# A change to a kernel

A Trainium2 kernel in raw Bass. Each change is traced through the code before it is run; then its result is given, and at the end why.

## The inputs

From the reference program:

~~~python
D_MODEL = 1024
BATCH = 1
SEQ = 256
DEPTH = 2
N_MEM = 256
D_FF = 2816
EPS = 1e-6
GLA_HEADS = 4
GLA_DK = D_MODEL // 2 // GLA_HEADS
GLA_DV = D_MODEL // GLA_HEADS
GLA_GATE_RANK = 16
GLA_GATE_TAU = 16.0
GLA_CHUNK = 64
MLA_HEADS = 8
MLA_Q_RANK = 384
MLA_KV_RANK = 256
MLA_NOPE = 128
MLA_ROPE = 64
MLA_DV = 128
ROPE_BASE = 10000.0
Q_BLOCK = 128
MEM_HEADS = 4
MEM_DH = 128
MEM_Q_WIDTH = MEM_HEADS * MEM_DH
MIX_WIDTH = D_MODEL + MEM_Q_WIDTH
GLA_WIDTHS = (GLA_HEADS * GLA_DK, GLA_HEADS * GLA_DK, GLA_HEADS * GLA_DV,
              GLA_GATE_RANK, GLA_HEADS * GLA_DV, MEM_Q_WIDTH)
GLA_IN = sum(GLA_WIDTHS)
GLA_SPLITS = tuple(int(c) for c in np.cumsum(GLA_WIDTHS)[:-1])
MLA_WIDTHS = (MLA_Q_RANK, MLA_KV_RANK, MLA_ROPE, MEM_Q_WIDTH)
MLA_IN = sum(MLA_WIDTHS)
MLA_SPLITS = tuple(int(c) for c in np.cumsum(MLA_WIDTHS)[:-1])
N_GLA = (DEPTH + 1) // 2
N_MLA = DEPTH // 2
DEPTH_2 = 1
D_MIX = D_MODEL
D_LRU = D_MIX // 2
LRU_HEADS = 8
CONV_WIDTH = 4
LRU_C = 8.0
def setup_inputs(seed=0):
    out = dict(first_inputs(seed))
    for name, value in second_inputs(seed + 1).items():
        if name != "x":
            out[name + "_2"] = value
    return out
def setup_inputs(seed=0):
    import zlib
    import numpy as np
    out = dict(_drawn_inputs(seed))
    spreads = {}
    factors = {'ffn1_norm': 3.083,
     'ffn2_norm': 3.936,
     'mem_norm': 7.709,
     'memq_norm': 8.0,
     'memk_norm': 8.0,
     'gla_out_norm': 4.093,
     'mla_q_norm': 8.0,
     'mla_kv_norm': 8.0,
     'mla_qn_norm': 8.0,
     'mla_qr_norm': 8.0,
     'mla_kn_norm': 8.0,
     'mla_kr_norm': 8.0,
     'norm1_g_2': 4.01,
     'conv_b_2': 3.542,
     'lru_ba_f_2': 29.041,
     'lru_bx_f_2': 27.014,
     'lru_ba_b_2': 33.028,
     'lru_bx_b_2': 21.443,
     'norm2_g_2': 4.974,
     'normf_g_2': 22.856}
    for name, (base, spread) in spreads.items():
        noise = np.random.default_rng([zlib.crc32(name.encode()), seed]).standard_normal(out[name].shape)
        drawn = base * np.exp(spread * noise) if base else spread * noise
        out[name] = __import__('jax').numpy.asarray(drawn.astype(out[name].dtype))
    for name, factor in factors.items():
        out[name] = (out[name] * factor).astype(out[name].dtype)
    return out
~~~

## The kernel

This version passes the check below. Parts that the changes do not touch are left out, as marked.

~~~python
from contextlib import ExitStack
import concourse.bass as bass
from concourse import mybir
import numpy as np
ALU = mybir.AluOpType
ACT = mybir.ActivationFunctionType
AX = mybir.AxisListType
F32 = mybir.dt.float32
F32R = mybir.dt.float32r
BF16 = mybir.dt.bfloat16
I32 = mybir.dt.int32
P = 128
D = 1024
KD = D // P
T = 256
# ... lines 16 to 18 left out
HALF = 512
# ... lines 20 to 23 left out
GH, GDK, GDV, GRANK, GC = 4, 128, 256, 16, 64
# ... lines 25 to 34 left out
NE, CAP, FE = 16, 32, 2048
# ... lines 36 to 39 left out
SLOT = 2048
# ... lines 41 to 50 left out
NVA = _pack([("ffn1", 16), ("ffn2", 16), ("mix", 16), ("mem", 16), ("norm1", 8), ("norm2", 8), ("gla_b", 4),
             ("memq", 2), ("memk", 2), ("mlaq", 3), ("mlakv", 2), ("qn", 1), ("kn", 1), ("kr", 1), ("qr", 1),
             ("conv_w", 16), ("conv_b", 4)])
NVB = _pack([("ba_f", 4), ("ba_b", 4), ("bx_f", 4), ("bx_b", 4), ("lam_f", 4), ("lam_b", 4)])
C_ID, C_ONES, C_BLK, C_ROT, C_CAUSAL, C_GMASK, C_IOTA, C_PIDX, C_EPS, C_MEAN, C_SEL, C_PART = 0, 128, 256, 384, 512, 640, 768, 800, 801, 802, 930, 947
NCONST = 979
# ... lines 57 to 94 left out
def program(nc, A, out):
    ctx = ExitStack()
    with ctx:
        def sem(name):
            return ctx.enter_context(nc.semaphore(name))
        def place(name, n):
            at = -(-nc.sbuf_base // 32) * 32
            return ctx.enter_context(nc.sbuf_tensor(name, [P, n], F32)), at
        ARENA = 18304
        bulk, bulk_at = place("bulk", 10 * SLOT + ARENA)
        keep, keep_at = place("keep", 52736 - 10 * SLOT - ARENA)
# ... lines 106 to 120 left out
        memhat = words(KD * T).rearrange("p (k t) -> p k t", k=KD)
        memT = words(KD * T).rearrange("p (k t) -> p k t", k=KD)
        cst = words(NCONST)
        ident, ones = cst[:, C_ID:C_ID + P], cst[:, C_ONES:C_ONES + P]
        blk, rotm = cst[:, C_BLK:C_BLK + P], cst[:, C_ROT:C_ROT + P]
        causal, gmask = cst[:, C_CAUSAL:C_CAUSAL + P], cst[:, C_GMASK:C_GMASK + P].bitcast(I32)
        mean = cst[:, C_MEAN:C_MEAN + P]
        iota, pidx, epsc = cst[:, C_IOTA:C_IOTA + CAP], cst[:, C_PIDX:C_PIDX + 1], cst[:, C_EPS:C_EPS + 1]
        vec = words(NVA + NVB)
        lam8 = words(8)
        small = words(256)
# ... lines 132 to 136 left out
        rcol = small[:, 28:30]
        rounded = {}
        def hi(ap):
            n = 1
            for d in ap.shape[1:]:
                n *= d
            at = (bulk_at if ap.tensor.name == bulk.name else keep_at) + 4 * ap.offset
            key = (at, n)
            if key not in rounded:
                rounded[key] = nc.alloc_sbuf_tensor_at(f"part{at}", [P, n], F32R, offset=at)
            return bass.AP(rounded[key], 0, [[n, P]] + [list(d) for d in ap.ap[1:]])
        def as32(ap):
            return hi(ap).bitcast(F32)
        zero_bf = ctx.enter_context(nc.sbuf_tensor("zero_bf", [1, HALF], BF16))
        def vcol(name, i=0):
            base = VROW[name] + (NVA if name in ("ba_f", "bx_f", "lam_f", "ba_b", "bx_b", "lam_b") else 0)
            return vec[:, base + i:base + i + 1]
        ps = ctx.enter_context(nc.psum_tensor("ps", [P, 8, HALF], F32))
        def bank(b):
            return ps[:, b, :]
        ybank = ps[:, 4:8, :].rearrange("p (t h) n -> p t h n", t=TT)
        def yT(k):
            return ps[:, 4 + k // 2, (k % 2) * T:(k % 2 + 1) * T]
        def slot(s):
            return wall[:, s * SLOT:(s + 1) * SLOT]
# ... lines 162 to 165 left out
        def wide(b):
            w = (1, 2, None, 8, 7, 4, 6, 3, 0, 5)[b]
            if w is None:
                return keep[:, 2 * KD * T:4 * KD * T]
            return bulk[:, 2 * w * SLOT:2 * (w + 1) * SLOT]
        ident_loaded = sem("ident_loaded")
        const_loaded = sem("const_loaded")
# ... lines 173 to 178 stand in the diff
        alpha_loaded = sem("alpha_loaded")
        gout_loaded = sem("gout_loaded")
        rope_loaded = sem("rope_loaded")
        four_loaded = sem("four_loaded")
        router_loaded = sem("router_loaded")
# ... lines 184 to 189 left out
        gu_hi = sem("gu_hi")
        dn_hi = sem("dn_hi")
        gu_split = sem("gu_split")
# ... lines 193 to 218 left out
        rsum_done = sem("rsum_done")
# ... lines 220 to 228 left out
        xnT_act = sem("xnT_act")
# ... lines 230 to 233 left out
        zero_ready = sem("zero_ready")
# ... lines 235 to 304 left out
        def out_of(name):
            _, _, eng, n = where[name]
            return (act_out if eng == "act" else dve_out), n
        def tbank(name):
            return bank(where[name][1])
# ... lines 310 to 531 left out
        def w_hi(f, b, i):
            return view((9232, 0)[1 - b if f == 3 else b] + i * SLOT, SLOT)
# ... lines 534 to 547 left out
        alow_w = view(17664, KD * GRANK).rearrange("p (k c) -> p k c", k=KD)
# ... lines 549 to 574 left out
        xe = flat(memhat)[:, 3 * HALF:3 * HALF + KD * CAP].rearrange("p (k s) -> p k s", k=KD)
        eout = flat(xT)[:, 0:2 * HALF].rearrange("p (h n) -> p h n", h=2)
        E0 = 8 * SLOT
# ... lines 578 to 586 left out
        rw = cst[:, C_BLK:C_BLK + 2 * P].rearrange("p (k e) -> p k e", k=KD)
        sel, mean_part = cst[:, C_SEL:C_SEL + NE + 1], cst[:, C_PART:C_PART + CAP]
        normf = flat(memT)[:, D:2 * D]
        gain2 = small[:, 240:240 + KD]
        mhalf = small[:, 248:248 + TT]
        mem_rows = slot(8).rearrange("p (t d) -> p t d", t=TT)
# ... lines 593 to 609 left out
        def _(sp):
            def w8(w, c0, n):
                return w.rearrange("(k p) n -> p k n", p=P)[:, :, c0:c0 + n]
            def gu_loads(f, c, b):
                L, second = f // 2, f % 2
                wg, wu = [A[f"ffn{second + 1}_w_{n}"][L] for n in ("gate", "up")]
                after(sp, gu_used, f, c)
                if f % 2 and isinstance(c, int) and c == 1:
                    sp.wait_ge(wout_used, (3, CAT // 2 + 3)[f // 2])
                for i, w in enumerate((wg, wu)):
                    src = w.rearrange("(k p) n -> p k n", p=P)[:, :, bass.ds(c * CW, CW)]
                    landing = gate0_loaded if isinstance(c, int) and f == c == i == 0 else gu_ready[b]
                    sp.dma_start(slot(3 * b + i).rearrange("p (k n) -> p k n", k=KD), src).then_inc(landing, 16)
            def dn_load(f, c, b):
                wd = A[f"ffn{f % 2 + 1}_w_down"][f // 2]
                after(sp, dn_used, f, c)
                if f % 2 and isinstance(c, int) and c == 1:
                    sp.wait_ge(wout_used, (CAT // 2, CAT)[f // 2])
                src = wd.rearrange("(j p) n -> p j n", p=P)[:, bass.ds(c * 2, 2), :]
                sp.dma_start(slot(3 * b + 2).rearrange("p (j n) -> p j n", j=2), src).then_inc(dn_ready[b], 16)
            def ffn_chunk(f, c, b):
                gu_loads(f, c, b)
                dn_load(f, c, b)
            def ffn_loads(f):
# ... lines 634 to 639 stand in the diff
                    dn_load(0, 1, 1 - p)
                else:
                    ffn_chunk(f, 0, p)
                    ffn_chunk(f, 1, 1 - p)
                with sp.Fori(1, N_ODD) as i:
                    ffn_chunk(f, 2 * i, p)
                    ffn_chunk(f, 2 * i + 1, 1 - p)
                ffn_chunk(f, NCH - 1, p)
            def mix_loads(n0, n1):
                for n in range(n0, n1):
# ... lines 650 to 653 left out
                    if n >= MIX_SLOTS:
                        mix_slot_free(sp, n - MIX_SLOTS)
                    s = mslot(key)
                    if what.startswith("memkv"):
                        dst, src = s.rearrange("p (k n) -> p k n", k=KD), w8(A["mem_w_kv"][int(what[-1])], i * CW, CW)
                    elif what == "gla":
                        dst, src = s.rearrange("p (k n) -> p k n", k=KD), w8(A["gla_w_in"][0], i, CW)
                    elif what == "mla":
                        dst, src = s.rearrange("p (k n) -> p k n", k=KD)[:, :, 0:i[1]], w8(A["mla_w_in"][0], i[0], i[1])
                        if i[1] < CW:
                            sp.dma_start(s.rearrange("p (k n) -> p k n", k=KD)[:, :, i[1]:CW],
                                         w8(A["mla_w_in"][0], i[0] + P, ROPE)).then_inc(mix_ready[n % MIX_SLOTS], 16)
                    elif what == "uq":
# ... lines 667 to 670 left out
                        for dst, c, width in parts[:-1]:
                            src = w8(A["mla_w_uq"][0], i * 384 + c, width)
                            sp.dma_start(dst, src).then_inc(mix_ready[n % MIX_SLOTS], 16)
                        dst, c, width = parts[-1]
                        src = w8(A["mla_w_uq"][0], i * 384 + c, width)
                    elif what == "ukv":
                        dst = s.rearrange("p (k n) -> p k n", k=2)
                        src = w8(A["mla_w_ukv"][0], i * D, D)
                    elif what == "win2":
                        dst, src = s.rearrange("p (k n) -> p k n", k=KD), w8(A["w_in_2"], i * CW, CW)
                    elif what == "wout2":
                        dst = s.rearrange("p (j n) -> p j n", j=2)
                        src = A["w_out_2"].rearrange("(c j p) n -> c p j n", p=P, j=2)[i]
                    else:
                        dst = s.rearrange("p (j n) -> p j n", j=2)
                        src = A["w_out"][int(what[-1])].rearrange("(c j p) n -> c p j n", p=P, j=2)[i]
                    sp.dma_start(dst, src).then_inc(mix_ready[n % MIX_SLOTS], 16)
            def expert_load(e, i, n):
                w = A[("w_gate_2", "w_up_2", "w_down_2")[i // 4]]
                w = w[bass.ds(e, 1)].rearrange("a k n -> (a k) n") if not isinstance(e, int) else w[e]
                if i < 8:
                    src = w.rearrange("(p k) n -> p (k n)", p=P)[:, (i % 4) * 2 * SLOT:(i % 4 + 1) * 2 * SLOT]
                else:
                    src = w.rearrange("(j p b) n -> j p (b n)", j=NJ, p=P)[i - 8]
                sp.dma_start(wide(wide_of(n)), src).then_inc(moe_ready[wide_of(n)], 16)
            sp.dma_start(ident, A["const"][:, C_ID:C_ID + P]).then_inc(ident_loaded, 16)
            for t in range(TT):
                sp.dma_start(xn[:, t, :], A["x"][0][t * P:(t + 1) * P, :]).then_inc(x_loaded[t], 16)
# ... lines 699 to 702 left out
            sp.dma_start(rope_t, A["rope"]).then_inc(rope_loaded, 16)
# ... lines 704 to 706 left out
            sp.wait_ge(gu_used, NFFN * NCH)
            for i, key in enumerate(LATE):
                sp.dma_start(mslot(key).rearrange("p (k n) -> p k n", k=KD), w8(A["w_in_2"], key[1] * CW, CW)).then_inc(late_loaded[i], 16)
            mix_loads(NMLA + 5, len(mix_slots))
            sp.wait_ge(dn_used, NFFN * NCH)
            for i in range(12):
                if i == 0:
                    sp.wait_ge(tile_done, done("fo3"))
                if i == 2:
                    sp.wait_ge(lru_in, 1)
                if i == 3:
                    sp.wait_ge(tile_done, done("fb3"))
                if i == 4:
                    sp.wait_ge(lru_out, 2)
                if i in (5, 7):
                    sp.wait_ge(wout_used, CAT + (2, 4)[(i - 5) // 2])
                if i >= WIDES:
                    sp.wait_ge(moe_used, i - WIDES + 1)
                expert_load(0, i, i)
            with sp.Fori(0, 4) as q:
                for m in range(36):
                    sp.wait_ge(moe_used, 36 * q + 12 + m - RING + 1)
                    expert_load(3 * q + 1 + m // 12, m % 12, 12 + m)
                sp.sem_inc(moe_last, 16)
            for m in range(35):
                sp.wait_ge(moe_used, 36 * 4 + 12 + m - RING + 1)
                expert_load(13 + m // 12, m % 12, 12 + m)
            sp.wait_ge(moe_used, 36 * 4 + 12 + 35 - RING + 1)
            w = A["w_down_2"][NE - 1].rearrange("(j p b) n -> j p b n", j=NJ, p=P)[NJ - 1]
            for h, landing in ((0, moe_ready[wide_of(47)]), (1, moe_last)):
                dst = wide(wide_of(47)).rearrange("p (b n) -> p b n", b=4)[:, :, h * HALF:(h + 1) * HALF]
                sp.dma_start(dst, w[:, :, h * HALF:(h + 1) * HALF]).then_inc(landing, 16)
            for t in range(TT):
                for h, ready in ((1, out_done), (0, out_act)):
                    sp.wait_ge(ready, t + 1)
                    sp.dma_start(out[0][t * P:(t + 1) * P, h * HALF:(h + 1) * HALF],
                                 xn[:, t, h * HALF:(h + 1) * HALF]).then_inc(stored, 16)
            sp.wait_ge(stored, 32 * TT)
# ... lines 745 to 771 left out
        for p in (0, 2, 3, 1, 4, 5, 6, 7, 8, 9):
# ... lines 773 to 779 left out
            if p in (7, 8):
                task, sq_, _, *rest = pieces[-1]
# ... lines 782 to 797 left out
        def stat(at, h, i):
            return small[:, at + 8 * h + i:at + 8 * h + i + 2]
        def lru_bufs(dr):
            i_ = (ffnbuf.rearrange("p (k t) -> p k t", k=KD), memhat)[dr]
            return (memT, memhat)[dr][:, 0:CT, :], i_[:, CT:KD, :], (mixH, mixT)[dr][:, 0:CT, :], (v3(8208, CT, T), conv)[dr]
        @block.tensor
        def _(pe):
            def begin(name):
                if prev[name] is not None:
# ... lines 807 to 809 left out
            def fed(n, b):
                pe.wait_ge(xnT_dve, 4 * n + b + 1)
            def mean_square(n, to):
                pe.wait_ge(sum_done, n + 1)
                return pe.matmul(to[:, 0:T], mean, sq[:, 0:T], start=True, stop=True)
            def zero_y():
                for b in range(4, 8):
                    pe.matmul(bank(b), zero_bf[0:1, 0:P], zero_bf[0:1, :], start=True, stop=False,
                              skip_group_check=True)
            def ffn(f):
                n, p = (0, 2, 3, 5)[f], PAR[f]
                q = 1 - p
                def terms(b, i, j, k):
                    w_l, w_h = [hi(s).rearrange("p (k n) -> p k n", k=KD) for s in (slot(3 * b + i), w_hi(f, b, i))]
                    w_l, w_h = [w[:, k, j * P:(j + 1) * P] for w in (w_l, w_h)]
                    return (w_h, hi(xnT)[:, k, :]), (w_h, hi(xT_lo)[:, k, :]), (w_l, hi(xnT)[:, k, :])
                def gate_up_first(b):
                    if f:
                        pe.wait_ge(gu_split, NCH * f * 2 + 2)
                    for k in range(KD if f else 0):
                        if k % 2 == 0:
                            fed(n, k // 2)
                        for j in range(2):
                            for i in range(2):
                                y = ps[:, 2 * b + j, i * T:(i + 1) * T]
# ... lines 835 to 858 stand in the diff
                        for i in range(2):
                            if j == 0:
                                pe.wait_ge(gu_split, (c + NCH * f) * 2 + i + 1)
                            y = ps[:, 2 * b + j, i * T:(i + 1) * T]
# ... lines 863 to 868 stand in the diff
                    pe.wait_ge(hid_ready, c + NCH * f + 1)
                    w_l, w_h = [hi(s).rearrange("p (j n) -> p j n", j=2) for s in (slot(3 * b + 2), w_hi(f, b, 2))]
                    for d in range(KD):
                        for j in range(2):
                            wl, wh = [w[:, j, d * P:(d + 1) * P] for w in (w_l, w_h)]
                            h_h, h_l = hi(hid)[:, b, j, :], hi(hid_lo)[:, b, j, :]
                            for m, (w_, h_) in enumerate(((wh, h_h), (wh, h_l), (wl, h_h))):
                                ins = pe.matmul(yT(d), w_, h_, start=(first and d % 2 == j == m == 0),
                                                stop=(last and j == 1 and m == 2), skip_group_check=True)
                        if last and d in (1, 3, 5):
# ... lines 879 to 887 stand in the diff
                    down(2 * i - 1, q)
                    gate_up(2 * i + 1, q)
                    down(2 * i, p)
                gate_up(NCH - 1, p)
                down(NCH - 2, q)
                down(NCH - 1, p, last=True)
            def mem_turn():
                pe.wait_ge(r_done, 1)
                pe.wait_ge(mem_n, 2)
                for b in range(4):
                    begin(f"mh{b}")
                    for kk in range(2):
                        for t in range(TT):
                            k = 2 * b + kk
# ... lines 902 to 909 stand in the diff
                                    start=(k == 0), stop=(k == kn - 1))
                return ins
            def weights(key, k=KD):
                pe.wait_ge(mix_split, split_no[key] + 1)
                return [hi(s).rearrange("p (k n) -> p k n", k=k) for s in (mix_hi_part(key), mslot(key))]
            XNT, MEM = (hi(xnT), hi(xT_lo)), (hi(memH), hi(memT))
# ... lines 916 to 931 left out
            def mem_kv(L, n):
                pe.wait_ge(memT_done, L + 1)
                for h in range(EH):
# ... lines 935 to 937 left out
                    if h == 2:
                        end(mean_square(n, tbank(f"R{n}")))
# ... lines 940 to 944 left out
            def piece(name):
                _, sq, _, vals, m, _ = pieces[piece_no[name]]
# ... lines 947 to 956 left out
            def head_turn(kind, h):
                tag, n, causal_, _, _, before = kind
                begin(f"{tag}.tr{h}")
                pe.wait_ge(pn_done, before + h + 1)
                for mt in range(TT):
                    for t in range(TT):
                        if causal_ and mt > t:
                            continue
                        ins = pe.transpose(tbank(f"{tag}.tr{h}")[:, mt * T + t * P:mt * T + (t + 1) * P],
                                           pp[:, h % 4, t, mt * P:(mt + 1) * P], ident)
                end(ins)
            def head_values(kind, values, h):
                tag, n, causal_, _, _, before = kind
                begin(f"{tag}.pv{h}")
                pe.wait_ge(*out_of(f"{tag}.tr{h}"))
                for mt in range(TT):
                    q0 = P if causal_ and mt else 0
                    ins = pe.matmul(tbank(f"{tag}.pv{h}")[:, q0:T], values[:, mt, h * P:(h + 1) * P],
                                    pT[:, h % 2, mt * T + q0:(mt + 1) * T], start=(mt == 0), stop=(mt == 1),
                                    skip_group_check=True)
                end(ins)
            def heads(kind, scores, values):
                n = kind[1]
                for i in range(n + 3):
                    if scores is not None and i < n:
# ... lines 982 to 1000 left out
            def project_split(L, first, last):
                for n in range(first, last):
# ... lines 1003 to 1005 left out
                    for d in range(KD):
                        for j in range(2):
                            k = 2 * s + j
                            wh, wl = [part[:, j, d * P:(d + 1) * P] for part in w]
                            c_h, c_l = [hi(c)[:, k, :] for c in (catT_hi, catT)]
                            for m, (c_, w_) in enumerate(((c_h, wh), (c_l, wh), (c_h, wl))):
                                ins = pe.matmul(yT(d), w_, c_, start=(n == 0 and d % 2 == j == m == 0),
                                                stop=(n == CAT // 2 - 1 and j == 1 and m == 2), skip_group_check=True)
# ... lines 1014 to 1016 left out
            def project_out():
                for n, s in enumerate(WOUT2):
                    pe.wait_ge(*((four_low, 2 * n + 2) if n < 2 else (lru_out, n - 1)))
                    w = weights(("wout2", s), 2)
                    for d in range(KD):
                        for j in range(2):
                            k = 2 * s + j
                            wh, wl = [part[:, j, d * P:(d + 1) * P] for part in w]
                            m_h, m_l = [hi(part)[:, k, :] for part in (mixH, mixT)]
                            for m, (m_, w_) in enumerate(((m_h, wh), (m_l, wh), (m_h, wl))):
                                ins = pe.matmul(yT(d), w_, m_, start=(n == 0 and d % 2 == j == m == 0),
                                                stop=(n == 3 and j == 1 and m == 2), skip_group_check=True)
                        if n == 3 and d in (1, 3, 5):
# ... lines 1030 to 1035 stand in the diff
                    ins = pe.transpose(yT(k)[:, t * P:(t + 1) * P], xn[:, t, k * P:(k + 1) * P], ident)
                    if t and k % 2:
                        ins.then_inc(x_turned, 1)
            ffn(0)
            mem_kv(0, 1)
            fed(1, 3)
# ... lines 1042 to 1048 left out
            for k in range(KD):
                for m, (w_, x_) in enumerate(((alow_hi, xnT), (alow_hi, xT_lo), (alow_w, xnT))):
                    ins = pe.matmul(tbank("al")[0:GRANK, 0:T], hi(w_)[:, k, :], hi(x_)[:, k, :], start=(k == m == 0),
# ... lines 1052 to 1070 left out
            for t in range(TT):
                begin(f"kd{t}")
                for h in range(GH):
                    ins = pe.transpose(tbank(f"kd{t}")[:, h * P:(h + 1) * P], kdec[:, h, t * P:(t + 1) * P], ident)
# ... lines 1075 to 1267 left out
            def logits(b):
                pe.wait_ge(x_ready, 4 * 7 + b + 1)
                for k in (2 * b, 2 * b + 1):
                    g = k % 4 * CAP
                    pe.matmul(tbank("lo")[g:g + CAP, 0:T], rw[:, k, :], xT[:, k, :], start=(k < 4), stop=False,
                              skip_group_check=True)
# ... lines 1274 to 1280 left out
            def rows_back(t, h):
                begin(f"xr{2 * t + h}")
                for k in range(4):
                    ins = pe.matmul(tbank(f"xr{2 * t + h}")[:, k * P:(k + 1) * P], xT[:, 4 * h + k, t * P:(t + 1) * P],
                                    ident, start=(k == 0), stop=False, skip_group_check=True)
# ... lines 1286 to 1322 left out
            for i, (t, m, of) in enumerate(((0, tri, 0), (1, ones, 0), (1, tri, 1))):
                ins = pe.matmul(tbank("cum")[:, t * NE:(t + 1) * NE], m, mask[:, of, :], start=(i == 0), stop=(i != 1),
                                skip_group_check=True)
# ... lines 1326 to 1329 left out
            def gather(e, first=False):
                pe.wait_ge(onehot_ready, e + 1)
                for k in range(KD):
                    for t in range(TT):
                        b = bank(2) if first and k >= KD // 2 else bank(1)
                        ins = pe.matmul(b[:, T + k * CAP:T + (k + 1) * CAP], xn[:, t, k * P:(k + 1) * P], S1[:, t, :],
                                        start=(t == 0 and k in (0, KD // 2 if first else 0)), stop=(t == TT - 1),
                                        skip_group_check=True)
# ... lines 1338 to 1340 left out
            def combine(e, h, tiles=range(TT)):
                pe.wait_ge((eo_act, eo_dve)[h], e + 1)
                for t in tiles:
                    ins = pe.matmul(ybank[:, t, h, :], pe_T[:, t, :], eout[:, h, :], start=False, stop=False,
                                    skip_group_check=True)
                    ins.then_inc(y_done if h == 0 or t == 0 else cmb_done, 1)
            def expert(e, n0, q, first=False, third=False):
                def landed_wide(i):
                    n = n0 + i
                    pe.wait_ge(moe_ready[wide_of(n)], 16 * load_turn(n) + (36 // RING * 16 * q if q is not None else 0))
# ... lines 1351 to 1418 left out
        def _(act):
# ... lines 1420 to 1424 left out
            def feed(n, late=True):
                gname, g0 = GAINS[n]
                for b in range(4):
                    act.wait_ge(x_ready, 4 * n + b + 1)
                    if late:
                        for k in (2 * b, 2 * b + 1):
                            ins = act.activation(hi(xnT)[:, k, :], xT[:, k, :], ACT.Copy, scale=vcol(gname, g0 + k))
                        ins.then_inc(xnT_act, 1)
# ... lines 1433 to 1436 left out
            def root(of):
                act.activation(rrow, of, ACT.Sqrt, bias=epsc).then_inc(r_root, 1)
            def feed_normed(n):
                gname, g0 = GAINS[n]
                for b in range(4):
                    act.wait_ge(xs_done, 4 * (1, 4).index(n) + b + 1)
                    for k in (2 * b, 2 * b + 1):
                        ins = act.activation(hi(xnT)[:, k, :], xs[:, k, :], ACT.Copy, scale=vcol(gname, g0 + k))
                    ins.then_inc(xnT_act, 1)
            def split_gu(f, c, b):
                gu_landed(act, f, c, b)
                after(act, gu_used, f, c)
                for i in range(2):
                    act.activation(hi(w_hi(f, b, i)), slot(3 * b + i), ACT.Copy).then_inc(gu_hi, 1)
            def split_dn(f, c, b):
                dn_landed(act, f, c, b)
                after(act, dn_used, f, c)
                act.activation(hi(w_hi(f, b, 2)), slot(3 * b + 2), ACT.Copy).then_inc(dn_hi, 1)
            def split_mix(key):
# ... lines 1456 to 1459 left out
                if hi_before[n] is not None:
                    mix_slot_free(act, hi_before[n])
                act.activation(hi(mix_hi_part(key)), mslot(key), ACT.Copy).then_inc(mix_hi, 1)
            def split_ahead(key):
                after_next = SPLIT_AFTER.get(key)
                if after_next is not None:
                    split_mix(after_next)
            def split_cat(L, first, last):
                for s in WOUT[L][first:last]:
                    act.activation(hi(catT_hi)[:, 2 * s:2 * s + 2, :], catT[:, 2 * s:2 * s + 2, :],
                                   ACT.Copy).then_inc(cat_hi, 1)
            def ffn(f):
                p = PAR[f]
                q = 1 - p
# ... lines 1474 to 1484 stand in the diff
                    act.wait_ge(mem_ssq, 2)
                    act.activation(small[:, 18:20], small[:, 18:20], ACT.Sqrt, bias=epsc, scale=1.0 / D).then_inc(mem_ssq, 1)
                def chunk(c, b, gu=True, dn=True):
                    act.wait_ge(ga_done, c + NCH * f + 1)
                    act.activation(gate_sb[:, b], gate_sb[:, b], ACT.Silu).then_inc(gate_done, 1)
                    if isinstance(c, int) and f == c == 0:
                        for b_ in range(4):
                            evac(f"mh{b_}", memhat[:, 2 * b_:2 * b_ + 2, :], tbank(f"mh{b_}"))
# ... lines 1493 to 1509 left out
            def evac(name, dst, src=None, func=ACT.Copy, **kw):
                if where[name][2] != "act":
                    return
                act.wait_ge(tile_done, done(name))
                src = tbank(name)[:, 0:T] if src is None else src
                act.activation(dst, src, func, **kw).then_inc(act_out, 1)
# ... lines 1516 to 1528 left out
            def piece_squares(name):
                i = piece_no[name]
                _, sq, _, vals, _, _ = pieces[i]
# ... lines 1532 to 1534 left out
                for j, (v, _) in enumerate(vals):
                    ins = act.activation(sq[:, j * n:(j + 1) * n], v, ACT.Square)
                ins.then_inc(sq_done, 1)
            def piece_log(name):
                i = piece_no[name]
                _, _, rs, vals, _, inv = pieces[i]
# ... lines 1541 to 1543 left out
                evac(name, rs[:, 0:n], tbank(name)[:, 0:n], ACT.Ln, bias=epsc, scale=inv)
            def piece_root(name):
                _, _, rs, vals, _, _ = pieces[piece_no[name]]
# ... lines 1547 to 1559 left out
            def head_exp(kind, i):
                tag, n, causal_, _, at, before = kind
# ... lines 1562 to 1567 left out
            def head_copy(kind, h):
                tag, n, causal_, _, at, before = kind
                act.wait_ge(tile_done, done(f"{tag}.tr{h}"))
                bk = tbank(f"{tag}.tr{h}")
                if causal_:
                    act.activation(pT[:, h % 2, 0:T], bk[:, 0:T], ACT.Copy)
                    act.activation(pT[:, h % 2, 3 * P:4 * P], bk[:, 3 * P:4 * P], ACT.Copy).then_inc(act_out, 1)
                else:
                    act.activation(pT[:, h % 2, :], bk, ACT.Copy).then_inc(act_out, 1)
            def heads(kind, between={}):
                n = kind[1]
                for i in range(n + 2):
                    if (i, 0) in between:
                        between[i, 0]()
                    if i < n:
                        head_exp(kind, i)
                    if (i, 1) in between:
                        between[i, 1]()
# ... lines 1586 to 1604 stand in the diff
            feed(1, late=False)
            act.wait_ge(alow_loaded, 16)
            act.activation(hi(alow_hi), alow_w, ACT.Copy).then_inc(alow_high, 1)
            act.dma_start(alpha_w[0:GRANK, :], A["gla_w_alpha"][0]).then_inc(alpha_loaded, 16)
            act.dma_start(gout, A["gla_out_norm"][0].partition_broadcast(P)).then_inc(gout_loaded, 16)
            mem_kv(0, 1)
# ... lines 1611 to 1623 left out
            link(act.activation(lam8, vec[:, NVA + 16:NVA + 24], ACT.Abs))
            act.activation(small[:, 20:28], lam8, ACT.Exp, scale=-1.0).then_inc(lam_exp, 1)
# ... lines 1626 to 1655 left out
            def gla_squares():
                for t in range(TT):
                    for h in range(GH):
# ... lines 1659 to 1661 left out
                        act.activation(gt1[:, h, :], o_rows[:, t, h * GDV:(h + 1) * GDV], ACT.Square,
                                       accum_out=small[:, 32 + 4 * t + h:33 + 4 * t + h]).then_inc(go_ssq, 1)
            def gla_root():
                act.wait_ge(go_ssq, TT * GH)
                act.activation(small[:, 32:40], small[:, 32:40], ACT.Sqrt, bias=epsc, scale=1.0 / GDV).then_inc(go_ssq, 1)
# ... lines 1667 to 1759 left out
            act.dma_start(fc, A["four"]).then_inc(four_loaded, 16)
            act.wait_ge(rw_zero, 1)
            act.dma_start(rw[:, :, 0:NE], A["w_router_2"].rearrange("(k p) e -> p k e", p=P)).then_inc(router_loaded, 16)
            act.dma_start(gain2, A["norm2_g_2"].rearrange("(p k) -> p k", k=KD)).then_inc(gain2_loaded, 16)
            act.dma_start(normf, A["normf_g_2"].partition_broadcast(P)).then_inc(normf_loaded, 16)
# ... lines 1765 to 1770 left out
            for dr in range(2):
                r_, i_, a_, b_ = lru_bufs(dr)
# ... lines 1773 to 1776 left out
            for dr in range(2):
                r_, i_, a_, b_ = lru_bufs(dr)
# ... lines 1779 to 1782 left out
            for dr in range(2):
                r_, i_, a_, b_ = lru_bufs(dr)
# ... lines 1785 to 1787 left out
            def lru_root(dr):
                b_ = lru_bufs(dr)[3]
                act.wait_ge(l_m2, dr + 1)
                act.activation(b_, b_, ACT.Sqrt, scale=-1.0).then_inc(l_root, 1)
# ... lines 1792 to 1801 left out
            for h in range(2):
                act.wait_ge(lru_full, h + 1)
                act.activation(hi(mixH)[:, 2 * h:2 * h + 2, :], gel[:, 2 * h:2 * h + 2, :], ACT.Copy).then_inc(lru_high, 1)
# ... lines 1805 to 1815 left out
            def expert(e, first):
                act.wait_ge(moe_used, 12 * e + 4)
                act.activation(esilu, bank(0), ACT.Silu).then_inc(es_done, 1)
                act.wait_ge(tr_done, 2 * e + 1)
                act.activation(ehT, bank(0), ACT.Copy).then_inc(hT_ready, 1)
# ... lines 1821 to 1823 left out
                act.activation(eout[:, 0, :], bank(2), ACT.Copy).then_inc(eo_act, 1)
# ... lines 1825 to 1828 left out
            for n, (h, t) in enumerate((h, t) for h in range(2) for t in range(TT)):
                act.wait_ge(*((cmb_done, NE) if h and t else (y_done, 3 * NE - 2 + n)))
                act.activation(xn[:, t, h * HALF:(h + 1) * HALF], ybank[:, t, h, :], ACT.Square,
                               accum_out=small[:, 16 + 2 * h + t:17 + 2 * h + t]).then_inc(ssq_done, 1)
                if h:
# ... lines 1834 to 1836 left out
                    act.activation(ssq, ssq, ACT.Sqrt, bias=small[:, 16 + t:17 + t], scale=1.0 / D).then_inc(root_done, 1)
            for t in range(TT):
                act.wait_ge(z_done, t + 1)
                act.wait_ge(r_done, NFFN + 3 + t)
                act.activation(xn[:, t, 0:HALF], xn[:, t, 0:HALF], ACT.Copy, scale=small[:, 18 + t:19 + t]).then_inc(out_act, 1)
        @block.vector
        def _(dve):
# ... lines 1844 to 1848 left out
            def low(n, b, of):
                gname, g0 = GAINS[n]
                dve.wait_ge(xnT_act, 4 * n + b + 1)
# ... lines 1852 to 1881 left out
            def split_gu(f, c, b):
                for i in range(2):
                    dve.wait_ge(gu_hi, (c + NCH * f) * 2 + i + 1)
                    dve.tensor_tensor(hi(slot(3 * b + i)), slot(3 * b + i), as32(w_hi(f, b, i)), ALU.subtract).then_inc(gu_split, 1)
            def split_dn(f, c, b):
                dve.wait_ge(dn_hi, c + NCH * f + 1)
                dve.tensor_tensor(hi(slot(3 * b + 2)), slot(3 * b + 2), as32(w_hi(f, b, 2)), ALU.subtract).then_inc(dn_split, 1)
            def split_mix(key):
                dve.wait_ge(mix_hi, split_no[key] + 1)
                dve.tensor_tensor(hi(mslot(key)), mslot(key), as32(mix_hi_part(key)), ALU.subtract).then_inc(mix_split, 1)
            def split_ahead(key):
                after_next = SPLIT_AFTER.get(key)
                if after_next is not None:
                    split_mix(after_next)
            def split_cat(L, first, last):
                for n in range(first, last):
# ... lines 1898 to 1900 left out
                    dve.tensor_tensor(hi(catT)[:, 2 * s:2 * s + 2, :], c, as32(catT_hi)[:, 2 * s:2 * s + 2, :],
                                      ALU.subtract).then_inc(cat_split, 1)
            def lambdas():
                dve.wait_ge(lam_exp, 1)
                y, s_, s2, pl = small[:, 20:28], small[:, 200:208], small[:, 208:216], small[:, 216:224]
# ... lines 1906 to 1915 left out
                link(dve.scalar_tensor_tensor(out=pl, in0=vec[:, NVA + 16:NVA + 24], scalar=0.0, in1=pl, op0=ALU.min,
                                              op1=ALU.add))
                dve.tensor_scalar(lam8, pl, LRU_C, None, ALU.mult).then_inc(lam_done, 1)
            def ffn(f):
                n, p = (0, 2, 3, 5)[f], PAR[f]
                q = 1 - p
# ... lines 1922 to 1927 stand in the diff
                    dve.wait_ge(gu_used, c + NCH * f + 1)
                    dve.tensor_tensor(gate_sb[:, b], ps[:, 2 * b:2 * b + 2, 0:T], r2, ALU.mult).then_inc(ga_done, 1)
                    dve.tensor_tensor(up_sb, ps[:, 2 * b:2 * b + 2, T:2 * T], r2, ALU.mult).then_inc(gu_free, 1)
                    dve.wait_ge(gu_free, c + NCH * f + 1)
                    dve.wait_ge(gate_done, c + NCH * f + 1)
                    dve.tensor_tensor(gate_sb[:, b], gate_sb[:, b], up_sb, ALU.mult).then_inc(hid_full, 1)
                    after(dve, dn_used, f, c)
                    dve.wait_ge(hid_full, c + NCH * f + 1)
                    dve.tensor_copy(hi(hid)[:, b], gate_sb[:, b]).then_inc(hid_hi, 1)
# ... lines 1937 to 1943 stand in the diff
                        split_dn(f, c + 1, 1 - b)
                chunk(0, p)
                chunk(1, q)
                if f == 3:
                    lambdas()
                with dve.Fori(1, N_ODD - 1) as i:
# ... lines 1950 to 1957 left out
                    for i in range(2):
                        split_mix((("memkv0", None, "memkv1", "win2")[f], i))
            def mem_rows_normed():
                dve.wait_ge(mem_ssq, 3)
                link(dve.reciprocal(small[:, 18:20], small[:, 18:20]))
# ... lines 1963 to 1970 stand in the diff
                dve.wait_ge(tile_done, done(name))
                dve.tensor_copy(dst, tbank(name)[:, 0:T] if src is None else src).then_inc(dve_out, 1)
            def mem_kv(L, n):
                for h in range(EH):
                    if h % 2 == 0:
# ... lines 1976 to 1983 left out
            def norm_pieces(names):
                for name in names:
                    i = piece_no[name]
                    _, _, rs, vals, _, _ = pieces[i]
# ... lines 1988 to 2015 left out
            def heads(kind, between={}):
                n = kind[1]
                for i in range(n + 3):
                    if i < n:
                        head_max(kind, i)
                    if 1 <= i <= n:
                        head_norm(kind, i - 1)
                    if i >= 3:
                        head_out(kind, i - 3)
                    if (i, 1) in between:
# ... lines 2026 to 2034 stand in the diff
                take(1, b, 0.5)
            dve.wait_ge(alow_high, 1)
            dve.tensor_tensor(hi(alow_w), alow_w, as32(alow_hi), ALU.subtract).then_inc(alow_split, 1)
            mem_kv(0, 1)
            for w, c0, dst in (("q", 0, q_T), ("k", 512, k_T)):
# ... lines 2040 to 2064 left out
            decay = small[:, 224:240]
# ... lines 2066 to 2171 left out
            def squares(name):
                i = piece_no[name]
                _, sq_, _, vals, _, _ = pieces[i]
# ... lines 2175 to 2287 left out
            def one_minus_square(dr):
                r_, i_, a_, b_ = lru_bufs(dr)
# ... lines 2290 to 2295 left out
            def recurrence(dr):
                r_, i_, a_, b_ = lru_bufs(dr)
# ... lines 2298 to 2345 left out
            for h in range(2):
                k = slice(2 * h, 2 * h + 2)
                dve.wait_ge(lru_high, h + 1)
                dve.tensor_tensor(hi(mixT)[:, k, :], gel[:, k, :], as32(mixH)[:, k, :], ALU.subtract).then_inc(lru_out, 1)
# ... lines 2350 to 2357 left out
            dve.tensor_reduce(small[:, 40:42], both[:, :, 0:NE], AX.X, ALU.max, negate=True).then_inc(dve_out, 1)
            dve.wait_ge(*out_of("ls"))
            dve.wait_ge(r_done, NFFN + 2)
            dve.tensor_tensor(small[:, 40:42], small[:, 40:42], rcol, ALU.mult).then_inc(r_max, 1)
# ... lines 2362 to 2366 left out
            w_, src = work[0:NE, :], tbank("aft")[0:NE, 0:T]
# ... lines 2368 to 2392 left out
            def expert(e, before=True, ahead=False, own=False):
# ... lines 2394 to 2399 left out
                dve.tensor_tensor(ehid, esilu, bank(1), ALU.mult).then_inc(eh_done, 1)
# ... lines 2401 to 2406 left out
                dve.tensor_copy(flat(pe_T), bank(1)[:, 0:TT * P]).then_inc(peT_ready, 1)
# ... lines 2408 to 2410 left out
                dve.tensor_copy(eout[:, 1, :], bank(3)).then_inc(eo_dve, 1)
# ... lines 2412 to 2439 left out
        def _(pool):
            pool.memset(zero_bf[:, :], 0.0).then_inc(zero_ready, 1)
# ... lines 2442 to 2459 left out
            def mem_gain(L):
# ... lines 2461 to 2464 left out
                pool.tensor_tensor(hi(memT), memT, as32(memH), ALU.subtract).then_inc(memT_done, 1)
            norm_sum(0)
            for b in range(4):
                pool.wait_ge(*out_of(f"mh{b}"))
# ... lines 2469 to 2540 left out
NVEC = NVA + NVB + KD * GRANK
# ... lines 2542 to 2557 left out
    host.update(const=constants(), rope=rope_constants(), four=fourier_constants(), vecs=vectors(host))
# ... lines 2559 to 2567 left out
~~~

## The check

Each version is built for the chip and then run in the instruction-level simulator with its race detector on. The run must end, and the outputs must be finite and agree with the reference within bounds. A version can fail by a data race, a semaphore race, a deadlock, NaN or inf, wrong values, a read of memory that it has not written, or a refusal by the build. The simulator fills memory that was never written with NaN and refuses most reads of bytes that still belong to an earlier tile.

## Change 1, to the kernel above

~~~diff
--- before.py
+++ after.py
@@ -173,6 +173,7 @@
         x_loaded = [sem("x_loaded0"), sem("x_loaded1")]
         mem_loaded = sem("mem_loaded")
         gate0_loaded = sem("gate0_loaded")
+        gate0_half = sem("gate0_half")
         alow_loaded = sem("alow_loaded")
         alow_high = sem("alow_high")
         alow_split = sem("alow_split")
@@ -634,6 +635,8 @@
                 p = PAR[f]
                 if f == 0:
                     gu_loads(0, 0, p)
+                    sp.dma_start(cst[:, P:NCONST], A["const"][:, P:NCONST]).then_inc(const_loaded, 16)
+                    sp.dma_start(alow_w, A["vecs"][:, NVA + NVB:NVEC].rearrange("p (k c) -> p k c", k=KD)).then_inc(alow_loaded, 16)
                     gu_loads(0, 1, 1 - p)
                     dn_load(0, 0, p)
                     sp.dma_start(mem_rows, A["mem"][0].rearrange("(t p) d -> p t d", p=P)).then_inc(mem_loaded, 16)
@@ -835,24 +838,28 @@
                                 for m, (w_, x_) in enumerate(terms(b, i, j, k)):
                                     ins = pe.matmul(y, w_, x_, start=(k == i == m == 0), stop=(k == KD - 1 and m == 2),
                                                     skip_group_check=True)
-                    for m in range(0 if f else 3):
-                        for i in range(2):
-                            pe.wait_ge((gu_hi, gu_hi, gu_split)[m], i + 1)
-                            for k in range(KD):
-                                if i == 0 and k % 2 == 0:
-                                    if m == 0:
-                                        pe.wait_ge(xnT_act, k // 2 + 1)
-                                    if m == 1:
-                                        fed(n, k // 2)
-                                for j in range(2):
-                                    w_, x_ = terms(b, i, j, k)[m]
-                                    ins = pe.matmul(ps[:, 2 * b + j, i * T:(i + 1) * T], w_, x_, start=(k == i == m == 0),
-                                                    stop=(k == KD - 1 and m == 2), skip_group_check=True)
+                    for m, i in () if f else ((0, 0), (1, 0), (0, 1), (1, 1), (2, 0), (2, 1)):
+                        if m == i == 0:
+                            pe.wait_ge(gate0_half, 1)
+                        if m == 0 and i == 1:
+                            pe.wait_ge(gu_hi, 2)
+                        if m == 2:
+                            pe.wait_ge(gu_split, i + 1)
+                        for k in range(KD):
+                            if m == i == 0 and k == KD // 2:
+                                pe.wait_ge(gu_hi, 1)
+                            if m == i == 0 and k % 2 == 0:
+                                pe.wait_ge(xnT_act, k // 2 + 1)
+                            if m == 1 and i == 0 and k % 2 == 0:
+                                fed(n, k // 2)
+                            for j in range(2):
+                                w_, x_ = terms(b, i, j, k)[m]
+                                ins = pe.matmul(ps[:, 2 * b + j, i * T:(i + 1) * T], w_, x_, start=(k == i == m == 0),
+                                                stop=(k == KD - 1 and m == 2), skip_group_check=True)
                     ins.then_inc(gu_used, 1)
-                    if f == 0:
-                        pe.wait_ge(const_loaded, 16)
-                    mean_square(n, bank(4)).then_inc(rsum_done, 1)
-                def gate_up(c, b):
+                    if f:
+                        mean_square(n, bank(4)).then_inc(rsum_done, 1)
+                def gate_up(c, b, between=None):
                     if not (isinstance(c, int) and c < 2):
                         pe.wait_ge(gu_free, NCH * f + c - 1)
                     for j in range(2):
@@ -863,6 +870,8 @@
                             for k in range(KD):
                                 for m, (w_, x_) in enumerate(terms(b, i, j, k)):
                                     ins = pe.matmul(y, w_, x_, start=(k == m == 0), stop=(k == KD - 1 and m == 2))
+                            if between is not None and i == 0:
+                                between[j]()
                     ins.then_inc(gu_used, 1)
                 def down(c, b, first=False, last=False):
                     pe.wait_ge(dn_split, c + NCH * f + 1)
@@ -879,9 +888,13 @@
                             ins.then_inc(y_bank, 1)
                     ins.then_inc(dn_used, 1)
                 gate_up_first(p)
-                gate_up(1, q)
+                def first_mean():
+                    pe.wait_ge(const_loaded, 16)
+                    mean_square(0, bank(4)).then_inc(rsum_done, 1)
+                gate_up(1, q, between=None if f else (first_mean, mem_turn))
                 if f == 0:
-                    mem_turn()
+                    for b in range(4):
+                        pe.wait_ge(*out_of(f"mh{b}"))
                 down(0, p, first=True)
                 with pe.Fori(1, N_ODD) as i:
                     gate_up(2 * i, p)
@@ -902,8 +915,6 @@
                             ins = pe.transpose(tbank(f"mh{b}")[:, kk * T + t * P:kk * T + (t + 1) * P],
                                                mem_rows[:, t, k * P:(k + 1) * P], ident)
                     end(ins)
-                for b in range(4):
-                    pe.wait_ge(*out_of(f"mh{b}"))
             def turned_out(name, w, c0, src, kn):
                 for k in range(kn):
                     ins = pe.matmul(tbank(name)[:, 0:T], w[:, k, c0:c0 + P], src[:, k, :],
@@ -1030,6 +1041,8 @@
                             ins.then_inc(y_bank, 1)
                     ins.then_inc(wout_used, 1)
             pe.wait_ge(ident_loaded, 16)
+            for _ in range(4):
+                pe.matmul(bank(0)[:, 0:P], ident, ident, start=True, stop=True)
             for t in range(TT):
                 pe.wait_ge(x_loaded[t], 16)
                 for k in range(KD):
@@ -1474,11 +1487,12 @@
                 split_gu(f, 1, q)
                 split_dn(f, 0, p)
                 if f == 0:
+                    act.wait_ge(const_loaded, 16)
+                    act.activation(small[:, 46:47], epsc, ACT.Sqrt)
                     act.wait_ge(mem_loaded, 16)
                     for t in range(TT):
                         act.activation(memT[:, 4 * t:4 * t + 4, :], mem_rows[:, t, :], ACT.Square,
                                        accum_out=small[:, 18 + t:19 + t]).then_inc(mem_ssq, 1)
-                    act.wait_ge(const_loaded, 16)
                 act.wait_ge(rsum_done, f + 1)
                 root(bank(4)[:, 0:T])
                 if f == 0:
@@ -1586,19 +1600,20 @@
                     if i >= 2:
                         head_copy(kind, i - 2)
             act.dma_start(vec, A["vecs"][:, 0:NVA + NVB]).then_inc(vec_loaded, 16)
+            act.wait_ge(zero_ready, 1)
+            act.activation(small[0:1, 46:47], zero_bf[0:1, 0:1], ACT.Copy)
             act.wait_ge(vec_loaded, 16)
             gname, g0 = GAINS[0]
             for b in range(4):
+                if b == 3:
+                    act.wait_ge(gate0_loaded, 16)
+                    act.activation(hi(w_hi(0, 0, 0))[:, SLOT // 2:SLOT], slot(0)[:, SLOT // 2:SLOT], ACT.Copy).then_inc(gu_hi, 1)
                 act.wait_ge(x_ready, b + 1)
                 for k in (2 * b, 2 * b + 1):
                     ins = act.activation(hi(xnT)[:, k, :], xT[:, k, :], ACT.Copy, scale=vcol(gname, g0 + k))
                 ins.then_inc(xnT_act, 1)
-            act.wait_ge(gate0_loaded, 16)
-            act.activation(hi(w_hi(0, 0, 0)), slot(0), ACT.Copy).then_inc(gu_hi, 1)
             gu_landed(act, 0, 0, 0)
             act.activation(hi(w_hi(0, 0, 1)), slot(1), ACT.Copy).then_inc(gu_hi, 1)
-            act.dma_start(cst[:, P:NCONST], A["const"][:, P:NCONST]).then_inc(const_loaded, 16)
-            act.dma_start(alow_w, A["vecs"][:, NVA + NVB:NVEC].rearrange("p (k c) -> p k c", k=KD)).then_inc(alow_loaded, 16)
             for b in range(4):
                 squares(b)
             ffn(0)
@@ -1922,6 +1937,8 @@
                 split_gu(f, 1, q)
                 split_dn(f, 0, p)
                 inverse(n).then_inc(r_done, 1)
+                if f == 0:
+                    mem_rows_normed()
                 dve.wait_ge(r_done, f + 1)
                 def chunk(c, b, gu=True, dn=True):
                     r2 = rrow.unsqueeze(1).broadcast_to([P, 2, T])
@@ -1937,7 +1954,8 @@
                     dve.wait_ge(hid_hi, c + NCH * f + 1)
                     dve.tensor_tensor(hi(hid_lo)[:, b], gate_sb[:, b], as32(hid)[:, b], ALU.subtract).then_inc(hid_ready, 1)
                     if isinstance(c, int) and f == c == 0:
-                        mem_rows_normed()
+                        for b_ in range(4):
+                            evac(f"mh{b_}", memhat[:, 2 * b_:2 * b_ + 2, :], tbank(f"mh{b_}"))
                     if gu:
                         split_gu(f, c + 2, b)
                     if dn:
@@ -1963,8 +1981,6 @@
                 for t in range(TT):
                     dve.tensor_scalar(mem_rows[:, t, :], mem_rows[:, t, :], small[:, 18 + t:19 + t], None,
                                       ALU.mult).then_inc(mem_n, 1)
-                for b in range(4):
-                    evac(f"mh{b}", memhat[:, 2 * b:2 * b + 2, :], tbank(f"mh{b}"))
             def evac(name, dst, src=None):
                 if where[name][2] != "dve":
                     return
@@ -2026,9 +2042,12 @@
                         between[i, 1]()
             for b in range(4):
                 take(0, b, None)
+            dve.wait_ge(gate0_loaded, 16)
+            dve.tensor_copy(hi(w_hi(0, 0, 0))[:, 0:SLOT // 2], slot(0)[:, 0:SLOT // 2]).then_inc(gate0_half, 1)
             dve.wait_ge(vec_loaded, 16)
             for b in range(4):
                 low(0, b, xT)
+            dve.wait_ge(gate0_half, 1)
             split_gu(0, 0, 0)
             ffn(0)
             for b in range(4):
~~~

### Trace

1. Hunks in order.
- New semaphore `gate0_half`.
- SP: the const and alow DMAs enter `ffn_loads(0)` after `gu_loads(0, 0, p)`.
- PE `gate_up_first`: f=0 order is now (m,i) = (0,0),(1,0),(0,1),(1,1),(2,0),(2,1), and its mean square is kept only for `f` nonzero.
- PE `gate_up` gains `between`, called after i=0 of each j. `first_mean` and `mem_turn` are hooked into chunk 1, and the four `mh` waits move to before `down(0)`.
- PE: four dummy matmuls into bank 0.
- ACT: const wait moved up, dummy Sqrt to `small[:, 46:47]`, dummy Copy from `zero_bf`, half of gate 0 rounded before b=3, and its two DMAs removed.
- DVE: rounds the other half, calls `mem_rows_normed` before chunk 0, and evacuates `mh` inside chunk 0.

2. Gate 0 halves. A slot is 2048 words laid out as 8 × 256. DVE writes words 0..1023 (k=0..3) and increments `gate0_half`; ACT writes 1024..2047 (k=4..7) and increments `gu_hi`. Both first wait for `gate0_loaded` at 16. On PE, k=0 follows `pe.wait_ge(gate0_half, 1)`, k=3 likewise, and k=4 follows `pe.wait_ge(gu_hi, 1)`. Each k touches only its own 256 columns, so every read has its writer behind a wait.

3. Could `gu_hi` be off by one? ACT increments once for its half and once for `w_hi(0, 0, 1)`, a total of 2 as before. `split_gu(0,0,0)` on DVE waits 1 then 2, and it also needs DVE's own half: `dve.wait_ge(gate0_half, 1)` stands directly before it. Its in-place write to `slot(0)` comes after the ACT read (`gu_hi` 1) and the DVE read (`gate0_half` 1). The semaphore has one increment and a threshold of 1, so no other increment can meet either wait.

4. Do the reordered PE terms keep the sum? In bank 2b+j the only start is at k=i=m=0. On the chip it clears the bits of the whole 2 KiB bank (the Trainium skill, PSUM page). The first write at i=1 is (m=0,k=0), where the bits are clear, so it overwrites; later terms add. Each column half gets 8×3 products. `xnT` is waited for through k=6 (value 4) in (0,0), and `xT_lo` in (1,0) through `fed`. (0,1) has `gu_hi` 2, (1,1) follows it, and (2,i) has `gu_split` i+1. All operands are present and the sum is complete.

5. Do the halves create a circular wait? DVE finishes all four `take(0, b, None)` before waiting for gate 0. ACT stops at b=3 only for a DMA, then for `x_ready` 4, which DVE has already issued. DVE `low` waits for ACT's `xnT_act`. SP loads x before `ffn_loads`. No cycle here.

6. The moved DMAs. `cst[:, P:NCONST]` excludes ident. `alow_w` is arena words 17664..17791, while f=0 high weights occupy 0..6143 and 9232..15375. Each DMA still brings 16 to its own semaphore. PE waits for `const_loaded` in `first_mean` before reading `mean`, and ACT waits before reading `epsc`. Full allocation of the arena is in omitted lines; the printed views do not overlap.

7. Delayed mean square: can `sq` or bank 4 be overwritten first? `mean_square(0)` waits `sum_done` 1, then writes bank 4, whose x transposes were taken earlier. Until `rsum_done`, ACT does `split_gu(0,1)`, `split_dn(0,0)` and squares into `memT`; in the old order these did not depend on the mean square either. Chunk 0 on DVE needs `r_done`, which follows root and therefore `rsum_done`. The product is read before any of the newly later work.

8. Chunk 1 on PE, by hand: j=0,i=0 after `gu_split` 3, then `first_mean`; j=0,i=1 after `gu_split` 4; j=1,i=0; `mem_turn`; j=1,i=1; `gu_used` 2. Each interrupted group has already closed with `stop` at k=7,m=2. The next start in that bank clears bits only, leaving the i=0 data intact. The means and `mh` tiles must be outside banks 0–3: the old `mem_turn` ran while gate/up 0 and 1 were both unread there. The omitted table is the direct statement.

9. Deadlock over `r_done` and `mem_n`? DVE: `split_gu(0,1)`, `split_dn(0,0)`, `inverse`, `mem_rows_normed`. `inverse` needs ACT root, which needs `rsum_done` from `first_mean`, which needs only `gu_split` 3. `mem_rows_normed` needs `mem_ssq` 3: two squares plus the root, issued by ACT after root without waiting for chunk 0. `mem_n` reaches 2, and PE enters `mem_turn`. Had DVE kept this call inside chunk 0, PE would still have advanced, since `gu_used` 1 precedes. The chain ends at the weights and mem DMAs.

10. The `mh` evacuation. ACT's stays after its chunk-0 Silu; DVE's is after `hid_ready` 1. `ga_done` 1 needs `gu_used` 1, already given. PE finishes j=1,i=1 and then waits `out_of(f"mh{b_}")` for all b before `down(0)` starts banks 4..7. Neither evacuation needs `down(0)`. Chunk 0 has no other printed `dve_out` increment, so the DVE evacuation numbering stays as it was. If two `mh` tiles shared a bank, `begin` would wait for an evacuation that is still reachable.

11. Bank 4: ACT reads it for root while PE may want `mh` there. `mem_turn` opens with `pe.wait_ge(r_done, 1)`, and DVE's inverse follows `r_root`. The read has finished. PE's remaining gate/up writes during `mh` evacuation go to chunk 1's pair, other banks than the ones read.

12. `mem_rows` is squared by ACT, scaled by DVE after `mem_ssq` 3, and transposed after `mem_n` 2. The transposes now precede `gu_used` 2, so a reuse guarded by that count is only better protected. `small[:, 18:20]` passes through the same counts and `link`.

13. Dummies. The ident matmuls follow `ident_loaded`, write 128 columns of bank 0, and `gate_up_first` restarts that bank on the same queue, where matmuls finish in program order (the Trainium skill, TensorE page). The ACT Copy waits `zero_ready`; bf16 in, fp32 SBUF out is legal. The dummy Sqrt follows `const_loaded` and reads a positive constant. Both ACT writes to column 46 are on one FIFO engine, and no printed line reads it; printed neighbours are 40:42 and 200 upward. Omitted `stat` offsets cannot be checked.

14. Build: closures `mem_turn`, `mem_rows_normed` and `evac` exist when `ffn(0)` is called, and `first_mean` is defined inside it before its use. DVE fp32 to float32r copying already serves `hi(hid)`. One semaphore is added; the total is not fully printed.

15. Weighing: no printed fault survives. The riskiest new access is PE's read of a gate weight written by two engines, closed by `pe.wait_ge(gate0_half, 1)` together with `pe.wait_ge(gu_hi, 1)` at k=4; next is bank 4–7 reuse, closed by the `mh` waits before `down(0)`. The version is expected to pass, with residual doubt over column 46 and omitted aliases.

Verdict before the run: it passes the check (chance of passing: 86 in 100).

### Result

The version failed with a data race.

~~~text
RaceCondition: Single-core race (core 0)
WRITE(keep) without proper synchronization with prior op WRITE(keep) which is Activation instruction #2, but this WRITE is only synchronized with Activation instructions through #0.
Prior Instruction I-7797 : ACT Activation wait:S[zero_ready]>=1 out=[dt.float32@keep_set+13462:[[13952, 1], [1, 1]]] in=[dt.bfloat16@zero_bf_set:[[512, 1], [1, 1]], 0, 1, 0] func=ActivationFunctionType.Copy 
Current Instruction I-7825 : ACT Activation wait:S[const_loaded]>=16 out=[dt.float32@keep_set+13462:[[13952, 128], [1, 1]]] in=[dt.float32@keep_set+13089:[[13952, 128], [1, 1]], 0, 1, 0] func=ActivationFunctionType.Sqrt 
~~~

## Trying a fix

The prior write is I-7797, the new `act.activation(small[0:1, 46:47], zero_bf[0:1, 0:1], ACT.Copy)`: Activation #2, word 13462 of `keep`, one partition. The current write is I-7825, the new Sqrt into `small[:, 46:47]`: the same word on 128 partitions. Partition 0 is written twice. The Sqrt waits for `const_loaded`, which SP's DMA raises; no wait of ACT covers its own Copy, so its knowledge ends at #0. Step 13 took the one FIFO engine for an order between the writes; the check asks for a completion wait. The repair can supply one before the Sqrt. `xnT_act` at 4 does it: ACT's four gain steps, issued after the Copy, raise it. A second column could meet a left-out use of `small`; this wait needs neither column nor semaphore. No other printed pair of dummy writes on ACT has this slip.

~~~diff
--- before.py
+++ after.py
@@ -1489,4 +1489,5 @@
                 if f == 0:
                     act.wait_ge(const_loaded, 16)
+                    act.wait_ge(xnT_act, 4)
                     act.activation(small[:, 46:47], epsc, ACT.Sqrt)
                     act.wait_ge(mem_loaded, 16)
~~~

The fourth `xnT_act` increment belongs to an ACT instruction issued after the Copy, so waiting for it orders the Copy before the Sqrt. The four increments are already issued, hence no deadlock; the fifth comes from `feed(1)`, after this wait, so no count is disturbed. What remains is a fault hidden behind the first: a left-out use of column 46, the dummy matmuls in bank 0, or the moved `mh` evacuations. A pass is likely. Chance of passing: 83 in 100.

The patched version passed the check.

The run confirms that `act.wait_ge(xnT_act, 4)` removes the reported race (not run on a chip). The four gain steps come after the Copy, so the wait covers more than the Copy alone and bars the Sqrt from overlapping them; a `then_inc` on the Copy would be narrower. The forecast's "the fifth comes from `feed(1)`" is not borne out: the call is `feed(1, late=False)`, and the increment printed in `feed` stands under `if late:`; `feed_normed` prints another.

## Why change 1 failed

The deciding rule comes from the message: two overlapping ACT writes need a proven completion between them, and issue order does not count. Before the change no printed line wrote the scratch column, so there was no printed pair to order.

On a chip, no printed line reads column 46, so either final value would be harmless there. Only the checker objects, as far as the printed lines show (not run).

The trace in hindsight. Step 13 reached the exact pair and closed it wrongly. It assumed that a FIFO queue completes the first write before the second is issued, and that a race needs a reader. The Trainium skill's PSUM page calls ScalarE's queue strict FIFO, but its VectorE page reports stale same-engine reads, including a ScalarE accumulator output used as the next op's `scale`.

The printed code showed the convention. ACT raises `mem_ssq` and then issues `act.wait_ge(mem_ssq, 2)` before its own Sqrt of `small[:, 18:20]`, and change 1 itself adds `dve.wait_ge(gate0_half, 1)` for DVE's own copy. The patched version follows it with a count that ACT itself raises.

Step 15 then kept column 46 only as a residual doubt, when the clash was between two printed lines. Step 9 is also too narrow where it says that `first_mean` needs only `gu_split` 3: it waits for `const_loaded` at 16 and for `sum_done` 1 as well, which did not cause this failure. Step 8 is wrong that gate/up 0 was still unread when the old `mem_turn` ran: that turn waited for `mem_n` 2, which DVE raised in chunk 0 only after its reads of gate/up 0. So the old order says nothing about the banks of gate/up 0; this did not cause the failure either. Steps 2 and 3, on the gate halves and their counts, hold.

To carry over. When a raw kernel gains throwaway instructions, compare their outputs with each other as well as with live data: two overlapping writes on ACT need a wait that covers the first one's completion or an explicit drain between them, or separate words, even if nothing reads them.
